# A change to a kernel

A Trainium2 kernel in Tile. Each change is traced through the code before it is run; then its result is given, and at the end why.

## The inputs

From the reference program:

~~~python
D_MODEL = 1024
BATCH = 1
SEQ = 1024
DEPTH = 2
CHUNK = 64
Q_BLOCK = 128
HEAD_DIM = 64
NEG_INF = -1e30
LN_EPS = 1e-5
RMS_EPS = 1e-6
MLA_HEADS = 8
MLA_Q_RANK = 384
MLA_KV_RANK = 256
MLA_NOPE = 64
MLA_ROPE = 32
MLA_V = 64
ROPE_THETA = 10000.0
SWA_HEADS = 8
SWA_KV_HEADS = 2
SWA_WINDOW = 128
SWA_LEFT_CHUNKS = SWA_WINDOW // CHUNK
FOX_HEADS = 8
CK_HEADS = 8
CK_LEFT_CHUNKS = 8
REL_MAX = 256
REL_TABLE = REL_MAX + CHUNK
D_FF = -(-8 * D_MODEL // (3 * 256)) * 256
DEEPNORM_ALPHA = (2 * DEPTH) ** 0.25
DEEPNORM_BETA = (8 * DEPTH) ** -0.25
AB_SPLITS = (MLA_Q_RANK, MLA_KV_RANK, MLA_ROPE, SWA_HEADS * HEAD_DIM, SWA_KV_HEADS * HEAD_DIM, SWA_KV_HEADS * HEAD_DIM)
CD_SPLITS = (FOX_HEADS * HEAD_DIM,) * 3 + (FOX_HEADS,) + (CK_HEADS * HEAD_DIM,) * 3
AB_MIX = MLA_HEADS * MLA_V + SWA_HEADS * HEAD_DIM
CD_MIX = (FOX_HEADS + CK_HEADS) * HEAD_DIM
kernel_name = 'hybrid_chunk_causal_mla_swa_fox_relpos_deepnorm'
_drawn_inputs = setup_inputs
def setup_inputs(seed: int = 0) -> dict:
    key = jax.random.key(seed)
    ks = jax.random.split(key, 20)
    ne, no = (DEPTH + 1) // 2, DEPTH // 2
    f32 = jnp.float32
    def normal(k, shape, scale):
        return jax.random.normal(k, shape, f32) * scale
    def gain(k, shape):
        return 1.0 + normal(k, shape, 0.02)
    return {
        'x': normal(ks[0], (BATCH, SEQ, D_MODEL), 1.0),
        'ab_w_in': normal(ks[1], (ne, D_MODEL, sum(AB_SPLITS)), D_MODEL ** -0.5),
        'ab_q_norm': gain(ks[2], (ne, MLA_Q_RANK)),
        'ab_w_uq': normal(ks[3], (ne, MLA_Q_RANK, MLA_HEADS * (MLA_NOPE + MLA_ROPE)), MLA_Q_RANK ** -0.5),
        'ab_kv_norm': gain(ks[4], (ne, MLA_KV_RANK)),
        'ab_w_ukv': normal(ks[5], (ne, MLA_KV_RANK, MLA_HEADS * (MLA_NOPE + MLA_V)), MLA_KV_RANK ** -0.5),
        'ab_sinks': normal(ks[6], (ne, SWA_HEADS), 0.5),
        'ab_w_out': normal(ks[7], (ne, AB_MIX, D_MODEL), DEEPNORM_BETA * AB_MIX ** -0.5),
        'cd_w_in': normal(ks[8], (no, D_MODEL, sum(CD_SPLITS)), D_MODEL ** -0.5),
        'cd_b_forget': jax.random.uniform(ks[9], (no, FOX_HEADS), dtype=f32, minval=1.0, maxval=5.0),
        'cd_rel_bias': normal(ks[10], (no, REL_TABLE, CK_HEADS), 0.2),
        'cd_w_out': normal(ks[11], (no, CD_MIX, D_MODEL), DEEPNORM_BETA * CD_MIX ** -0.5),
        'ln1_g': gain(ks[12], (DEPTH, D_MODEL)),
        'ln1_b': normal(ks[13], (DEPTH, D_MODEL), 0.02),
        'ffn_w_gate': normal(ks[14], (DEPTH, D_MODEL, D_FF), D_MODEL ** -0.5),
        'ffn_w_up': normal(ks[15], (DEPTH, D_MODEL, D_FF), D_MODEL ** -0.5),
        'ffn_w_down': normal(ks[16], (DEPTH, D_FF, D_MODEL), DEEPNORM_BETA * D_FF ** -0.5),
        'ln2_g': gain(ks[17], (DEPTH, D_MODEL)),
        'ln2_b': normal(ks[18], (DEPTH, D_MODEL), 0.02),
    }
def setup_inputs(seed=0):
    import zlib
    import numpy as np
    out = dict(_drawn_inputs(seed))
    spreads = {}
    factors = {'ab_q_norm': 8.0, 'ab_kv_norm': 8.0, 'ab_sinks': 74.785, 'cd_rel_bias': 8.0}
    for name, (base, spread) in spreads.items():
        noise = np.random.default_rng([zlib.crc32(name.encode()), seed]).standard_normal(out[name].shape)
        drawn = base * np.exp(spread * noise) if base else spread * noise
        out[name] = jnp.asarray(drawn.astype(out[name].dtype))
    for name, factor in factors.items():
        out[name] = (out[name] * factor).astype(out[name].dtype)
    return out
~~~

## The kernel

This version passes the check below. Parts that the changes do not touch are left out, as marked.

~~~python
import math
from contextlib import ExitStack
import numpy as np
import concourse.bass as bass
import concourse.tile as tile
from concourse import mybir
from concourse.masks import make_identity
from concourse._compat import with_exitstack
F32 = mybir.dt.float32
F32R = mybir.dt.float32r
AF = mybir.ActivationFunctionType
ALU = mybir.AluOpType
PSUM = bass.MemoryType.PSUM
DRAM = bass.MemoryType.DRAM
S = 1024
D = 1024
P = 128
KT = D // P
TT = S // P
HD = 64
FF = 2816
NF = FF // P
ALPHA = 4.0 ** 0.25
LN_EPS = 1e-5
RMS_EPS = 1e-6
NEG = -1e30
WC = 512
CFG = dict(gp=30, wrp=3, whp=6, sp=3, hp=6, bp=2, tp=11, pd=3, ps=2, pt=2, pv=1)
def fv(ap):
    return ap.bitcast(F32)
class Core:
    def __init__(self, ctx, tc):
        self.nc = nc = tc.nc
        self.tc = tc
        pool = lambda name, bufs, **kw: ctx.enter_context(tc.tile_pool(name=name, bufs=bufs, **kw))
        self.cp = pool("cp", 1)
        self.gp = pool("gp", CFG["gp"])
        self.wrp = pool("wrp", CFG["wrp"])
        self.whp = pool("whp", CFG["whp"])
        self.sp = pool("sp", CFG["sp"])
        self.hp = pool("hp", CFG["hp"])
        self.bp = pool("bp", CFG["bp"])
        self.tp = pool("tp", CFG["tp"])
        self.mp = pool("mp", 4)
        self.stp = pool("stp", 2)
        self.dp = pool("dp", 1, space=DRAM)
        self.pd = pool("pd", CFG["pd"], space=PSUM)
        self.ps = pool("ps", CFG["ps"], space=PSUM)
        self.pt = pool("pt", CFG["pt"], space=PSUM)
        self.pv = pool("pv", CFG["pv"], space=PSUM)
        self.n = 0
        self.wpool = True
        self.bank = 0
        self.ident = self.cp.tile([P, P], F32, name="ident")
        make_identity(nc, self.ident)
        self.mhalf = self.cp.tile([P, 1], F32, name="mhalf")
        nc.gpsimd.memset(self.mhalf, -0.5)
    def nm(self, s):
        self.n += 1
        return f"{s}_{self.n}"
    def g(self, dt=F32R):
        return self.gp.tile([P, 1024], dt, tag="g", name=self.nm("g"))
    def h(self, dt=F32R):
        return self.hp.tile([P, 1024], dt, tag="h", name=self.nm("h"))
    def w(self):
        return self.whp.tile([P, 2, WC], F32R, tag="wh", name=self.nm("wh"))
    def wflat(self):
        return self.w().rearrange("p l c -> p (l c)")
    def s(self):
        return self.sp.tile([P, 1024], F32, tag="s", name=self.nm("s"))
    def t(self):
        return self.tp.tile([P, 512], F32, tag="t", name=self.nm("t"))
    def b(self):
        return self.bp.tile([P, 1024], F32, tag="b", name=self.nm("b"))
    def m(self, w=1, tag="m"):
        return self.mp.tile([P, 8], F32, tag=tag, name=self.nm("m"))[:, 0:w]
    def psd(self):
        return self.pd.tile([P, 512], F32, tag="d", name=self.nm("pd"))
    def pss(self):
        return self.ps.tile([P, 512], F32, tag="s", name=self.nm("ps"))
    def pst(self):
        return self.pt.tile([P, 512], F32, tag="t", name=self.nm("pt"))
    def psv(self):
        return self.pv.tile([P, 512], F32, tag="v", name=self.nm("pv"))
    def split(self, hi, lo, src):
        self.nc.scalar.copy(hi, src)
        self.nc.vector.tensor_tensor(lo, src, fv(hi), op=ALU.subtract)
    def weight(self, src, cols, hl=None):
        raw = self.wrp.tile([P, WC], F32, tag="wr", name=self.nm("wr"))[:, 0:cols]
        if hl is None:
            hl = self.w()
        hl = hl[:, :, 0:cols]
        self.nc.sync.dma_start(raw, src)
        if self.wpool:
            self.nc.scalar.copy(hl[:, 0, :], raw)
            self.nc.gpsimd.tensor_tensor(hl[:, 1, :], raw, fv(hl[:, 0, :]), op=ALU.subtract)
        else:
            self.split(hl[:, 0, :], hl[:, 1, :], raw)
        return hl
    def ftile(self, src, tile=lambda: None):
        return [self.weight(src[i], 512, tile()) for i in range(2)]
    def mm3(self, out, stat, mov, first, last, more=False):
        for i, (a, c) in enumerate(((0, 0), (0, 1), (1, 0))):
            self.nc.tensor.matmul(out, stat[a], mov[c], start=first and i == 0, stop=last and i == 2, skip_group_check=more)
    def fproj(self, ws, xt, half):
        out = self.psd()
        for k in range(KT):
            hl = ws[k // 4]
            c = (k % 4) * P
            self.mm3(out, (hl[:, 0, c : c + P], hl[:, 1, c : c + P]), self.feat(xt, k, half), k == 0, k == KT - 1)
        return out
    def load_row_bcast(self, ap):
        t = self.b()
        self.nc.sync.dma_start(t, ap.partition_broadcast(P))
        return t
    def rstd(self, var, eps):
        r = self.m()
        self.nc.gpsimd.tensor_scalar(r, var, 1.0, eps, op0=ALU.mult, op1=ALU.add)
        r2 = self.m(1, "r2")
        self.nc.gpsimd.tensor_tensor(r2, r, self.mhalf, op=ALU.pow)
        return r2
    def ln_stats(self, y):
        nc = self.nc
        st = self.stp.tile([P, 2, 6], F32, tag="st", name=self.nm("st"))
        for i in range(2):
            nc.vector.bn_stats(st[:, i, :], y[:, i * 512 : i * 512 + 512])
        mv = self.m(2, "mv")
        nc.vector.bn_aggr(mv, st)
        return mv, self.rstd(mv[:, 1:2], LN_EPS)
    def ln_turn(self, y, xt, tt):
        nc = self.nc
        for q in range(2):
            p = self.pst()
            for k in range(4):
                c = (q * 4 + k) * P
                nc.tensor.transpose(p[:, k * P : k * P + P], y[:, c : c + P], self.ident)
            o = slice(tt % 4 * P, tt % 4 * P + P)
            for k in range(2):
                hi, lo = (x[q * 2 + k][tt // 4][:, :, o] for x in xt)
                self.split(hi, lo, p[:, k * 256 : k * 256 + 256].rearrange("p (k c) -> p k c", k=2))
    def ln_pipe(self, y, g, b, turn, done, short=(), sums=None):
        st = {}
        nc = self.nc
        def stats(i):
            if sums is None:
                mv, r = self.ln_stats(y[i])
                return mv[:, 0:1], -1.0, r
            ns = self.m(1, "ns")
            nc.vector.tensor_scalar(ns, sums[i][:, 0:1], sums[i][:, 1:2], -1.0 / D, op0=ALU.add, op1=ALU.mult)
            sq = self.m(1, "sq")
            nc.scalar.activation(self.h(F32), y[i], AF.Square, bias=ns, accum_out=sq)
            r = self.m()
            nc.gpsimd.tensor_scalar(r, sq, 1.0 / D, LN_EPS, op0=ALU.mult, op1=ALU.add)
            r2 = self.m(1, "r2")
            nc.gpsimd.tensor_tensor(r2, r, self.mhalf, op=ALU.pow)
            return ns, 1.0, r2
        def push(i):
            if 0 <= i - 1 < TT and i - 1 not in short:
                yt = y[i - 1]
                mean, sign, r = st[i - 1]
                nm = self.m(1, "nm")
                nc.vector.scalar_tensor_tensor(nm, mean, sign, r, op0=ALU.mult, op1=ALU.mult)
                nc.scalar.activation(yt, yt, AF.Identity, bias=nm, scale=r)
                nc.vector.tensor_tensor(yt, yt, g, op=ALU.mult)
            if i < TT:
                st[i] = stats(i)
            if i in short:
                yt = y[i]
                mean, sign, r = st[i]
                for op, s, row in ((ALU.subtract if sign < 0 else ALU.add, mean, g), (ALU.mult, r, b)):
                    for o in (slice(0, 512), slice(512, D)):
                        nc.vector.scalar_tensor_tensor(yt[:, o], yt[:, o], s, row[:, o], op0=op,
                                                       op1=ALU.mult if row is g else ALU.add)
                        if row is b:
                            done(i, yt[:, o], o)
            z = i - 2
            if 0 <= z < TT and z not in short:
                nc.vector.tensor_tensor(y[z], y[z], b, op=ALU.add)
                done(z, y[z])
                if turn is not None:
                    turn(z)
            if turn is not None and i - 1 in short:
                turn(i - 1)
        return push
    def new_xt(self):
        return [[[self.g().rearrange("p (k c) -> p k c", k=2) for _ in range(2)] for _ in range(KT // 2)] for _ in range(2)]
    @staticmethod
    def feat(xt, k, half):
        return tuple(x[k // 2][half][:, k % 2, :] for x in xt)
    @staticmethod
    def feat_tt(xt, k, tt):
        o = slice(tt % 4 * P, tt % 4 * P + P)
        return tuple(x[k // 2][tt // 4][:, k % 2, o] for x in xt)
    def blocks(self):
        return {}
    def block(self, xb, name):
        if name not in xb:
            homes = {"b22": (self.h, self.h), "t4": (self.h, self.g)}.get(name, (self.g, self.g))
            xb[name] = [[x().rearrange("p (k c) -> p k c", k=2) for _ in range(2)] for x in homes]
        return xb[name]
    def turn_block(self, xb, name, src, tt):
        self.bank = (self.bank + 1) % 4
        p = (self.pst, self.psv, self.pst, self.psd)[self.bank]()
        for k in range(4):
            self.nc.tensor.transpose(p[:, k * P : k * P + P], src[:, k * P : k * P + P], self.ident)
        o = slice(tt % 4 * P, tt % 4 * P + P)
        hi, lo = self.block(xb, name)
        for k in range(2):
            self.split(hi[k][:, :, o], lo[k][:, :, o], p[:, k * 256 : k * 256 + 256].rearrange("p (k c) -> p k c", k=2))
    def turn_blocks(self, y, xb):
        def turn(tt):
            for i in range(2):
                self.turn_block(xb, f"b{i + 1}{1 + tt // 4}", y[tt][:, i * 512 : i * 512 + 512], tt)
        return turn
    def turn_sums(self, xr_scr, xb, tt):
        nc = self.nc
        a, b = slice(0, 512), slice(512, D)
        x, z = (self.s() if tt % 2 == 0 else self.b() for _ in range(2))
        for r, i in ((x, tt - 4), (z, tt)):
            nc.sync.dma_start(r, xr_scr[i * P : i * P + P, :])
        t1, t2, t3 = (self.t() for _ in range(3))
        for name, o, p, q in (("t1", t1, z[:, a], x[:, a]), ("t2", t2, z[:, b], t1),
                              ("t3", t3, z[:, b], z[:, a]), ("t4", t2, x[:, b], t2)):
            nc.vector.tensor_tensor(o, p, q, op=ALU.subtract)
            self.turn_block(xb, name, o, tt)
    def ffn(self, xb, y, xr_scr, wgu, wd, lng, lnb, turn_next, done, scr):
        half = NF // 2
        lo, hi = slice(0, 512), slice(512, 1024)
        ops = [{} for _ in range(half)]
        for j in range(half):
            for n in ("a11", "a12", "a22", "s1", "s2", "s3", "s4", "t1", "t2", "t3", "t4"):
                ops[j][n] = scr(n, [P, 512])
            b = lambda i, o: wd[(j + i * half) * P : (j + i * half + 1) * P, o]
            ops[j].update(b11=b(0, lo), b12=b(0, hi), b21=b(1, lo), b22=b(1, hi))
        self.gate_up(xb, xr_scr, wgu, ops)
        return self.down(y, xr_scr, ops, lng, lnb, turn_next, done)
    def hilo(self, src, hl):
        self.split(hl[:, 0], hl[:, 1], src)
        return hl
    def gate_up(self, xb, xr_scr, wgu, ops):
        nc = self.nc
        half = NF // 2
        order = [j + i * half for j in range(half) for i in range(2)]
        big = lambda: self.g().rearrange("p (l c) -> p l c", l=2)
        add = lambda o, x, z: nc.vector.tensor_tensor(o, x, z, op=ALU.add)
        sub = lambda o, x, z: nc.vector.tensor_tensor(o, x, z, op=ALU.subtract)
        def load(f, i, j):
            raw = self.wrp.tile([P, WC], F32, tag="wr", name=self.nm("wr"))
            nc.sync.dma_start(raw, wgu[2 * f + i, j])
            return raw
        def prep(f, w):
            a11, a21, a22 = load(f, 0, 0), load(f, 1, 0), load(f, 1, 1)
            st = self.s()
            sa, sb = st[:, 0:512], st[:, 512:1024]
            w["a11"] = self.hilo(a11, self.w())
            add(sa, a21, a22)
            w["s1"] = self.hilo(sa, big())
            sub(sa, sa, a11)
            w["s2"] = self.hilo(sa, big())
            sub(sb, a11, a21)
            a12 = load(f, 0, 1)
            w["a12"] = self.hilo(a12, self.w())
            w["s3"] = self.hilo(sb, big())
            w["a22"] = self.hilo(a22, self.w())
            sub(sa, a12, sa)
            w["s4"] = self.hilo(sa, big())
            return w
        def down_sums(j):
            o = ops[j]
            r1, r2 = self.g(F32), self.g(F32)
            b11, b12, b21, b22 = (r[:, c] for r in (r1, r2) for c in (slice(0, 512), slice(512, 1024)))
            for t, n in ((b11, "b11"), (b12, "b12"), (b21, "b21"), (b22, "b22")):
                nc.sync.dma_start(t, o[n])
            sub(b11, b12, b11)
            sub(b12, b22, b12)
            sub(b22, b22, b11)
            sub(b21, b21, b22)
            for t, n in ((b11, "t1"), (b12, "t3"), (b22, "t2"), (b21, "t4")):
                nc.gpsimd.dma_start(o[n], t)
        kept = {}
        def hidden(f, h0, h1):
            o = ops[f % half]
            put = lambda n, t: nc.gpsimd.dma_start(o[n], t)
            if f < half:
                kept[f] = h0, h1
                put("a11", h0)
                s3 = self.t()
                sub(s3, h0, h1)
                put("s3", s3)
                return
            a11, a21 = kept.pop(f - half)
            put("a12", h0)
            put("a22", h1)
            add(a21, a21, h1)
            put("s1", a21)
            sub(a11, a21, a11)
            put("s2", a11)
            s4 = self.t()
            sub(s4, h0, a11)
            put("s4", s4)
        def product(p, w, name, first=True):
            hi, lo = self.block(xb, name)
            for k in range(4):
                c = slice(k * P, k * P + P)
                self.mm3(p, (w[:, 0, c], w[:, 1, c]), (hi[k // 2][:, k % 2], lo[k // 2][:, k % 2]), first and k == 0, k == 3, not first)
        def head(w):
            p1 = self.psd()
            product(p1, w["a11"], "b11")
            u = self.t()
            nc.scalar.copy(u, p1)
            return p1, u
        def gate0(w, p1):
            product(p1, w["a12"], "b21", first=False)
            g = self.t()
            nc.scalar.activation(g, p1, AF.Silu)
            return g
        def m6(w, u):
            p = self.pss()
            product(p, w["s2"], "t2")
            nc.vector.tensor_tensor(u, p, u, op=ALU.add)
        def tail(f, w, u, g):
            p = self.pst()
            product(p, w["s3"], "t3")
            u3 = self.t()
            nc.vector.tensor_tensor(u3, p, u, op=ALU.add)
            p5 = self.psd()
            product(p5, w["s1"], "t1")
            c22 = self.t()
            nc.vector.tensor_tensor(c22, p5, u3, op=ALU.add)
            p = self.pss()
            product(p, w["a22"], "t4")
            nc.vector.tensor_tensor(u3, p, u3, op=ALU.add)
            nc.vector.tensor_tensor(u3, u3, g, op=ALU.mult)
            product(p5, w["s4"], "b22", first=False)
            nc.vector.tensor_tensor(u, p5, u, op=ALU.add)
            nc.scalar.activation(u, u, AF.Silu)
            nc.vector.tensor_tensor(c22, c22, u, op=ALU.mult)
            hidden(f, u3, c22)
        def plain(p, w, i, half):
            b = [f"b{k}{1 + half}" for k in (1, 2)]
            product(p, w[f"a{i}1"], b[0])
            product(p, w[f"a{i}2"], b[1], first=False)
        def plain_half(w, half):
            p = self.psd()
            plain(p, w, 1, half)
            g = self.t()
            nc.scalar.activation(g, p, AF.Silu)
            p = self.pss()
            plain(p, w, 2, half)
            nc.vector.tensor_tensor(g, p, g, op=ALU.mult)
            return g
        pw = [{f"a{i + 1}{j + 1}": self.hilo(load(f, i, j), tile()) for i in range(2) for j in range(2)}
              for f, tile in zip(order, (self.w, big))]
        h0 = [plain_half(w, 0) for w in pw]
        h1 = plain_half(pw[0], 1)
        self.turn_sums(xr_scr, xb, 4)
        hidden(order[0], h0[0], h1)
        self.turn_sums(xr_scr, xb, 5)
        h1 = plain_half(pw[1], 1)
        nxt = prep(order[2], {})
        self.turn_sums(xr_scr, xb, 6)
        hidden(order[1], h0[1], h1)
        self.turn_sums(xr_scr, xb, 7)
        down_sums(0)
        for i, f in enumerate(order):
            if i < 2:
                continue
            w = nxt
            if i + 1 < NF:
                nxt = prep(order[i + 1], {})
            p1, u = head(w)
            m6(w, u)
            g = gate0(w, p1)
            if i % 2 == 1:
                down_sums(i // 2)
            tail(f, w, u, g)
    def down(self, y, xr_scr, ops, lng, lnb, turn_next, done):
        nc = self.nc
        n = NF // 2
        lo, hi = slice(0, 512), slice(512, 1024)
        add = lambda o, x, z: nc.vector.tensor_tensor(o, x, z, op=ALU.add)
        def parts(j, a, b, homes=None):
            raw = self.g(F32)
            nc.sync.dma_start(raw[:, lo], ops[j][a])
            nc.sync.dma_start(raw[:, hi], ops[j][b])
            h, l = (next(homes) if homes else self.wflat() for _ in range(2))
            self.split(h, l, raw)
            return h, l
        def mms(p, op, mt, first, last, more=False):
            h, l = op
            c = slice(mt * P, mt * P + P)
            self.mm3(p, (h[:, c], l[:, c]), (h[:, hi], l[:, hi]), first, last, more)
        def product(p, a, b, first=True, m=n):
            for j in range(m):
                op = parts(j, a, b)
                for mt in range(4):
                    mms(p[mt], op, mt, first and j == 0, j == n - 1, not first)
        bank_a = lambda: [self.psd(), self.psd(), self.psd(), self.psv()]
        bank_b = lambda: [self.pss(), self.pss(), self.pst(), self.pst()]
        pa, pb = bank_a(), bank_b()
        product(pa, "a11", "b11")
        us = [self.s() for _ in range(2)]
        u = [us[mt // 2][:, mt % 2 * 512 : mt % 2 * 512 + 512] for mt in range(4)]
        for mt in range(4):
            nc.scalar.copy(u[mt], pa[mt])
        product(pb, "s1", "t1")
        for tt in range(TT):
            y[tt] = self.g(F32)
            nc.sync.dma_start(y[tt], xr_scr[tt * P : tt * P + P, :])
            nc.scalar.mul(y[tt], y[tt], ALPHA)
        for mt in range(4):
            add(y[4 + mt][:, hi], pb[mt], y[4 + mt][:, hi])
        product(pa, "a12", "b21", first=False)
        for mt in range(4):
            add(y[mt][:, lo], pa[mt], y[mt][:, lo])
        product(pb, "s4", "b22", first=False)
        for mt in range(4):
            add(y[mt][:, hi], pb[mt], y[mt][:, hi])
        push = self.ln_pipe(y, self.load_row_bcast(lng), self.load_row_bcast(lnb), turn_next, done, (TT - 2, TT - 1))
        pa = bank_a()
        product(pa, "s2", "t2")
        for mt in range(4):
            add(u[mt], pa[mt], u[mt])
            add(y[mt][:, hi], u[mt], y[mt][:, hi])
        pb = bank_b()
        kept = 4
        homes = iter([self.h() for _ in range(6)] + [self.s().bitcast(F32R), self.g()])
        product(pb, "s3", "t3")
        last = [parts(j, "a22", "t4", homes) for j in range(n - kept, n)]
        for mt in range(4):
            push(mt)
        for mt in range(4):
            add(u[mt], pb[mt], u[mt])
            add(y[4 + mt][:, hi], u[mt], y[4 + mt][:, hi])
            add(y[4 + mt][:, lo], u[mt], y[4 + mt][:, lo])
        pa = bank_a()
        product(pa, "a22", "t4", m=n - kept)
        for mt in range(4):
            for j in range(kept):
                mms(pa[mt], last[j], mt, False, j == kept - 1)
            add(y[4 + mt][:, lo], pa[mt], y[4 + mt][:, lo])
            push(4 + mt)
        return push
class Row:
    def __init__(self, weight, pre, a, n, t, v, m):
        self.weight, self.pre, self.stages = weight, pre, (a, n, t, v, m)
def nop():
    pass
def chain(jobs):
    ready = jobs[0][0]()
    for i, (_, body) in enumerate(jobs):
        now, ready = ready, jobs[i + 1][0]() if i + 1 < len(jobs) else None
        yield from body(now)
def drain(gen):
    for _ in gen:
        pass
class Mixers(Core):
    def stream(self, groups):
        live = []
        def step(new, pump):
            if new is not None:
                live.insert(0, [new, 0])
                new.stages[0]()
            for age in (1, 2, 3, 4):
                if age == 2:
                    pump(0.5)
                for r in live:
                    if r[1] == age:
                        r[0].stages[age]()
            pump(1.0)
            for r in live:
                r[1] += 1
            while live and live[-1][1] > 4:
                live.pop()
        for make, fill, cost in groups:
            rows = make()
            total = sum(r.weight for r in rows)
            spent, due = [0.0], [0.0]
            def pump_to(x):
                while spent[0] < x:
                    c = next(fill, None)
                    if c is None:
                        spent[0] = float("inf")
                    else:
                        spent[0] += c
            for i, r in enumerate(rows):
                if i == 0:
                    r.pre()
                if i + 2 < len(rows):
                    rows[i + 2].pre()
                base, part = due[0], cost * r.weight / total
                step(r, lambda f: pump_to(base + part * f))
                due[0] = base + part
            if make is not groups[-1][0]:
                drain(fill)
        for _ in range(5):
            step(None, lambda f: None)
        drain(fill)
    def fproj_steps(self, ws, xt, half, nk, evac):
        out = self.psd()
        o = slice(half * 512, half * 512 + 512)
        for k in range(nk):
            hl = ws[k // 4]
            c = (k % 4) * P
            self.mm3(out, (hl[:, 0, c : c + P], hl[:, 1, c : c + P]), self.feat(xt, k, half), k == 0, k == nk - 1)
            if k % 2 == 1:
                yield 1.3
        evac(out, o)
        yield 0.0
    def tok_steps(self, xt, tt, ws, n, evac):
        p = self.psd()[:, 0:n]
        nk = len(ws)
        for k in range(nk):
            self.mm3(p, self.feat_tt(xt, k, tt), ws[k], k == 0, k == nk - 1)
            if k % 2 == 1:
                yield 6 * n / 2400.0
        evac(p, tt)
        yield 0.0
    def out_weights(self, wo, kts, j0, j1, tile):
        ws = []
        for j in range(j0, j1):
            n, k = j // 4, kts[j % 4]
            ws.append(self.weight(wo[k * P : k * P + P, n * 512 : n * 512 + 512], 512, tile().rearrange("p (l c) -> p l c", l=2)))
        return ws
    def out_proj(self, o_scr, x_src, ws, kts, y, push=None, more=None, sums=None):
        nc = self.nc
        load = lambda tt: self.weight(o_scr[tt, :, kts[0] : kts[-1] + 1, :].rearrange("p k c -> p (k c)"), 512)
        nxt = load(0)
        if more is not None:
            ws = ws + more()
        for tt in range(TT):
            oh, nxt = nxt, load(tt + 1) if tt + 1 < TT else None
            if x_src is not None:
                nc.sync.dma_start(y[tt], x_src[tt * P : tt * P + P, :])
            for n in range(2):
                o = slice(n * 512, n * 512 + 512)
                p = self.psd()
                for i in range(4):
                    c = slice(i * P, i * P + P)
                    w = ws[n * 4 + i]
                    self.mm3(p, (oh[:, 0, c], oh[:, 1, c]), (w[:, 0], w[:, 1]), i == 0, i == 3)
                    if i % 2 == 1:
                        yield 1.3
                if x_src is not None:
                    nc.vector.scalar_tensor_tensor(y[tt][:, o], y[tt][:, o], ALPHA, p, op0=ALU.mult, op1=ALU.add)
                else:
                    if n == 0:
                        sums[tt] = self.m(2, "sm")
                    nc.vector.tensor_tensor_reduce(out=y[tt][:, o], in0=p, in1=y[tt][:, o], scale=1.0, scalar=0.0,
                                                   op0=ALU.add, op1=ALU.add, accum_out=sums[tt][:, n : n + 1])
            if push is not None:
                push(tt)
    def attention_rows(self, pre, qk, bias, vt, scale, lo_kb, store):
        nc = self.nc
        rows = []
        for j in range(TT // 2):
            pair = {}
            for qi in range(2):
                rows.append(self.attention_row(pre if j + qi == 0 else nop, qk, bias, vt, scale, lo_kb, store, j, qi, pair))
        return rows
    def attention_row(self, pre, qk, bias, vt, scale, lo_kb, store, j, qi, pair):
        nc = self.nc
        i = 2 * j + qi
        first, last = lo_kb(2 * j), 2 * j + 1
        k0 = lo_kb(i)
        nkb = i - k0 + 1
        w = nkb * P
        st = {}
        def a():
            sb = st["s"] = self.s()
            cuts = [0, w] if w <= 512 else [0, ((nkb + 1) // 2) * P, w]
            m = -3.0e38
            for x, y in zip(cuts[:-1], cuts[1:]):
                p = self.pss()[:, 0 : y - x]
                qk(p, i, k0 * P + x, y - x)
                m0, m = m, self.m(1, "mx")
                in1 = bias(i, k0 * P + x, y - x, w - x)
                nc.vector.tensor_tensor_reduce(out=sb[:, x:y], in0=p, in1=in1, scale=1.0, scalar=m0,
                                               op0=ALU.add, op1=ALU.max, accum_out=m)
            neg = self.m(1, "neg")
            nc.vector.tensor_scalar(neg, m, -scale, 1.0, op0=ALU.mult, op1=ALU.mult)
            sm = st["sm"] = self.m(1, "sm")
            nc.scalar.activation(sb[:, 0:w], sb[:, 0:w], AF.Exp, bias=neg, scale=scale, accum_out=sm)
        def n():
            sb, rc = st["s"], self.m(1, "rc")
            nc.vector.reciprocal(rc, st["sm"])
            nc.gpsimd.tensor_scalar(sb[:, 0:w], sb[:, 0:w], rc, 1.0, op0=ALU.mult, op1=ALU.mult)
        def t():
            sb = st["s"]
            for g in range(first // 4, last // 4 + 1):
                if g not in pair:
                    pair[g] = [self.h().rearrange("p (k q) -> p k q", q=256) for _ in range(2)]
                b0, b1 = max(4 * g, k0), min(4 * g + 4, i + 1)
                z0, z1 = max(4 * g, first), min(4 * g + 4, last + 1)
                q = slice(qi * P, qi * P + P)
                for zz in ((z0, min(b0, z1)), (max(b1, z0), z1)):
                    if zz[1] > zz[0]:
                        for x in pair[g]:
                            nc.gpsimd.memset(fv(x[:, zz[0] - 4 * g : zz[1] - 4 * g, q]), 0.0)
                if b1 <= b0:
                    continue
                tp = self.pst()
                for kb in range(b0, b1):
                    nc.tensor.transpose(tp[:, (kb - b0) * P : (kb - b0) * P + P],
                                        sb[:, (kb - k0) * P : (kb - k0) * P + P], self.ident)
                src = tp[:, 0 : (b1 - b0) * P].rearrange("p (k q) -> p k q", q=P)
                dst = slice(b0 - 4 * g, b1 - 4 * g)
                self.split(pair[g][0][:, dst, q], pair[g][1][:, dst, q], src)
        def v():
            pv = st["pv"] = self.psv()[:, 0:256]
            c = 0
            for kb in range(first, last + 1):
                for l in range(2):
                    nc.tensor.matmul(pv, vt(kb), pair[kb // 4][l][:, kb % 4, :], start=c == 0,
                                     stop=c == 2 * (last + 1 - first) - 1)
                    c += 1
        def m():
            self.merge(st["pv"], 256, lambda o: store(j * 256, o), scale != 1.0)
        return Row(1.0 + nkb, pre, a, n, t, v if qi else nop, m if qi else nop)
    def merge(self, pv, w, store, spare=False):
        t = self.t()
        self.nc.scalar.copy(t[0:HD, 0:w], pv[HD:P])
        o = self.t()
        if spare:
            self.nc.scalar.copy(o[0:HD, 0:w], pv[0:HD])
            self.nc.gpsimd.tensor_tensor(o[0:HD, 0:w], o[0:HD, 0:w], t[0:HD, 0:w], op=ALU.add)
        else:
            self.nc.vector.tensor_tensor(o[0:HD, 0:w], pv[0:HD], t[0:HD, 0:w], op=ALU.add)
        store(o[0:HD, 0:w])
    def o_dst(self, o_scr, kt, row, q0, nq):
        a = o_scr[q0 // P : q0 // P + nq // P, row : row + HD, kt, :]
        return a.rearrange("t p c -> p t c")
    def qk64(self, qt, ql, kt):
        nc = self.nc
        def f(p, i, c, w):
            q = slice(i * P, i * P + P)
            nc.tensor.matmul(p, qt[:, q], kt[:, c : c + w], start=True, stop=False)
            nc.tensor.matmul(p, ql[:, q], kt[:, c : c + w], start=False, stop=True)
        return f
    def pair_jobs(self, xt, wqk, i0, out, open_ln=None):
        nc = self.nc
        tiles = {}
        def q_evac(p, o):
            if "q" not in tiles:
                tiles["q"] = out["q"] = [self.g() for _ in range(4)]
                for ql, r in zip(tiles["q"][2:], (0, HD)):
                    nc.gpsimd.memset(fv(ql[HD - r : P - r, :]), 0.0)
            for t, ql, r in zip(tiles["q"][:2], tiles["q"][2:], (0, HD)):
                nc.scalar.mul(t[r : r + HD, o], p[r : r + HD], 0.125)
                nc.sync.dma_start(fv(t[HD - r : P - r, o]), fv(t[r : r + HD, o]))
                nc.vector.scalar_tensor_tensor(ql[r : r + HD, o], p[r : r + HD], 0.125, fv(t[r : r + HD, o]),
                                               op0=ALU.mult, op1=ALU.subtract)
        def k_evac(p, o):
            if "k" not in tiles:
                tiles["k"] = out["k"] = [self.g() for _ in range(2)]
            for t, r in zip(tiles["k"], (0, HD)):
                nc.scalar.copy(t[r : r + HD, o], p[r : r + HD])
                nc.vector.tensor_tensor(t[HD - r : P - r, o], p[r : r + HD], fv(t[r : r + HD, o]), op=ALU.subtract)
        def body(evac):
            def f(ws):
                for half in range(2):
                    yield from self.fproj_steps(ws, xt, half, KT, evac)
            return f
        if open_ln is not None:
            def both(ws):
                for half in range(2):
                    yield from self.fproj_steps(ws[0], xt, half, KT, q_evac)
                    yield from self.fproj_steps(ws[1], xt, half, KT, k_evac)
                    if half == 0:
                        open_ln(TT)
                        open_ln(TT + 1)
            return [(lambda: (self.ftile(wqk[i0]), self.ftile(wqk[i0 + 1])), both)]
        return [(lambda: self.ftile(wqk[i0]), body(q_evac)), (lambda: self.ftile(wqk[i0 + 1]), body(k_evac))]
    def v_jobs(self, xt, load, out):
        def evac(p, tt):
            if tt % 4 == 0:
                for q in range(2):
                    out.setdefault(q, []).append(self.g().rearrange("p (t h d) -> p t h d", t=4, h=2))
            for q in range(2):
                t = out[q][tt // 4][:, tt % 4]
                self.split(t[:, :, 0:HD], t[:, :, HD:P], p[:, q * P : q * P + P].rearrange("p (h d) -> p h d", d=HD))
        def body(ws):
            for tt in range(TT):
                yield from self.tok_steps(xt, tt, ws, 256, evac)
        return [(load, body)]
    def v_weights(self, src, nchunk):
        ws = [self.weight(src[i], 512) for i in range(nchunk)]
        return [(w[:, 0, c : c + 256], w[:, 1, c : c + 256]) for w in ws for c in (0, 256)]
    def mixer_cd(self, xt, wqk, wv, wf, bf, relb, o_scr, c_scr, out_early, open_ln):
# ... lines 690 to 692 left out
        def proj(n):
            jobs = []
            if n % 2 == 0:
                g = n // 2
                jobs += self.v_jobs(xt, lambda: self.v_weights(wv[g * 4 : g * 4 + 4], 4), vs[g])
            return self.pair_jobs(xt, wqk, 2 * n, qk[n], open_ln if n == 0 else None) + jobs
        def gate(w):
            st["cq"] = self.forget_gate(xt, w, bf, c_scr)
            yield 0.0
        first = proj(0)
        drain(chain(first[:1] + [(lambda: self.weight(wf, 64), gate)] + first[1:]))
        def make(n):
            def rows():
                typ, pair = n // 4, n % 4
                r = []
                for hh in range(2):
                    head = pair * 2 + hh
                    bt = {}
                    if typ == 0:
                        def pre(bt=bt, head=head):
                            bt[0] = self.b()
                            nc.sync.dma_start(bt[0], c_scr[head : head + 1, :].partition_broadcast(P))
                        bias = self.fox_bias(bt, st["cq"], head)
                        lo = lambda i: 0
                    else:
                        def pre(bt=bt, head=head):
                            bt[0] = self.b()
                            nc.sync.dma_start(bt[0][:, 0:640], relb[head])
                            nc.gpsimd.memset(bt[0][0:HD, 576:640], NEG)
                            nc.gpsimd.memset(bt[0][HD:P, 0:HD], NEG)
# ... lines 723 to 730 left out
            return rows
        cost = lambda n: 34.0 if n == 7 else 20.8 + (20.8 if n % 2 == 1 else 0.0)
        self.stream([(make(n), chain(proj(n + 1)) if n < 7 else out_early(), cost(n)) for n in range(8)])
    def fox_bias(self, bt, cq, head):
        nc = self.nc
        def f(i, c, w, rest):
            t = self.t()[:, 0:w]
            if c + w < (i + 1) * P:
                nc.scalar.activation(t, bt[0][:, c : c + w], AF.Identity, bias=cq[:, i, head : head + 1], scale=-1.0)
            else:
                nc.gpsimd.tensor_scalar(t, bt[0][:, c : c + w], -1.0, cq[:, i, head : head + 1], op0=ALU.mult, op1=ALU.add)
                nc.gpsimd.affine_select(out=t[:, w - P : w], in_=t[:, w - P : w], pattern=[[-1, P]],
                                        compare_op=ALU.is_ge, fill=NEG, base=0, channel_multiplier=1)
            return t
        return f
    def forget_gate(self, xt, w, bf, c_scr):
        nc = self.nc
        z = self.cp.tile([P, 8, 8], F32, name="fz")
        bfb = self.cp.tile([P, 8], F32, name="bfb")
# ... lines 750 to 756 left out
        t = self.pst()
        for tt in range(TT):
            nc.tensor.transpose(t[:, tt * 8 : tt * 8 + 8], fT[0:8, tt * P : tt * P + P], self.ident[0:8, 0:8])
        nc.vector.tensor_tensor(z, t[:, 0:64].rearrange("p (t h) -> p t h", h=8),
# ... lines 761 to 789 left out
        cq = self.cp.tile([P, 8, 8], F32, name="cq")
        t = self.pst()
        for tt in range(TT):
            nc.tensor.transpose(t[:, tt * 8 : tt * 8 + 8], cT[0:8, tt * P : tt * P + P], self.ident[0:8, 0:8])
        nc.vector.tensor_copy(cq, t[:, 0:64].rearrange("p (t h) -> p t h", h=8))
        return cq
    def swa_kv(self, xt, wqs, sinks, w):
        nc = self.nc
        sk = self.cp.tile([P, 8], F32, name="sk")
        nc.sync.dma_start(sk, sinks.partition_broadcast(P))
        nsk = self.cp.tile([P, 8], F32, name="nsk")
# ... lines 801 to 830 left out
        def evac(pr):
            def f(p, o):
                if len(out) < 2 * pr + 2:
                    out.extend(self.g() for _ in range(2))
                for z in range(2):
                    t = out[pr * 2 + z]
                    pz = p[z * HD : z * HD + HD]
                    nc.scalar.mul(t[hr, o], pz, 0.125)
                    nc.vector.scalar_tensor_tensor(t[lr, o], pz, 0.125, fv(t[hr, o]), op0=ALU.mult, op1=ALU.subtract)
            return f
        def body(pr):
            def f(ws):
                for half in range(2):
                    yield from self.fproj_steps(ws, xt, half, KT, evac(pr))
            return f
        return [(lambda pr=pr: self.ftile(wqs[2 + g * 2 + pr]), body(pr)) for pr in range(2)]
    def swa_rows(self, g, qs, swab, o_scr):
        bt = {}
        def pre():
            bt[0] = self.b().rearrange("p (h k) -> p h k", k=256)
            self.nc.sync.dma_start(bt[0], swab[g])
        return [self.swa_row(g, i, qs, bt, pre if i == 0 else nop, o_scr) for i in range(TT)]
    def swa_row(self, g, i, qs, bt, pre, o_scr):
        nc = self.nc
# ... lines 855 to 861 left out
        def a():
            sb = st["s"] = self.s().rearrange("p (h k) -> p h k", k=256)
            mx = self.m(4, "mx")
            for hp in range(2):
                p = self.pss().rearrange("p (h k) -> p h k", k=256)
                for z in range(2):
                    h = hp * 2 + z
                    nc.tensor.matmul(p[:, z, 0:kw], qs[h][:, q], kk[g][:, ks], start=True, stop=False)
                    nc.tensor.matmul(p[:, z, 0:kw], qs[h][:, q], kl[g][:, ks], start=False, stop=True)
                for z in range(2):
                    h = hp * 2 + z
# ... lines 873 to 882 left out
        def n():
            sb, es, sm, rc = st["s"], st["es"], st["sm"], self.m(4, "rc")
            nc.vector.tensor_tensor(sm, sm, es, op=ALU.add)
            nc.vector.reciprocal(rc, sm)
            for h in range(4):
                nc.gpsimd.tensor_scalar(sb[:, h, 0:kw], sb[:, h, 0:kw], rc[:, h : h + 1], 1.0, op0=ALU.mult, op1=ALU.mult)
        def t():
            sb = st["s"]
            pt = st["pt"] = [self.h().rearrange("p (k c) -> p k c", c=512) for _ in range(2)]
            for kb in range(nkb):
                tp = self.pst()
                for h in range(4):
                    nc.tensor.transpose(tp[:, h * P : h * P + P], sb[:, h, kb * P : kb * P + P], self.ident)
                self.split(pt[0][:, kb, :], pt[1][:, kb, :], tp)
        def v():
            pv = st["pv"] = self.psv()
            for kb in range(nkb):
                for l in range(2):
                    nc.tensor.matmul(pv, vs[g][:, k0 + kb, :], st["pt"][l][:, kb, :],
                                     start=kb + l == 0, stop=kb == nkb - 1 and l == 1)
        def m():
            def store(o):
                ov = o.rearrange("d (a b q) -> d b a q", a=2, b=2)
                for par in range(2):
                    nc.sync.dma_start(o_scr[i, par * HD : par * HD + HD, 4 + g * 2 : 6 + g * 2, :], ov[:, par])
            self.merge(st["pv"], 512, store)
        return Row(1.0, pre, a, n, t, v, m)
    def latent_jobs(self, xt, wcq, wkv, rope_t, cq_scr, kv_scr, kr_scr):
        nc = self.nc
        tab = self.cp.tile([P, 2, 8, 16], F32, name="ropet")
        nc.sync.dma_start(tab, rope_t)
        def weights(src, cols):
            hl = [self.weight(src[k], cols, None if k < 4 else self.g().rearrange("p (l c) -> p l c", l=2)) for k in range(KT)]
            return [(w[:, 0], w[:, 1]) for w in hl]
        def kv_evac(p, tt):
# ... lines 918 to 927 left out
            self.rms_store(p[:, 0:256], 256, kv_scr[tt])
            pend.append((kp, tt))
            if len(pend) > 1:
                kr_out()
        def kr_out():
            kp, tt = pend.pop(0)
            t = self.pst()[:, 0:P]
            nc.tensor.transpose(t, kp[:, 0:P], self.ident)
            kt = self.t().bitcast(F32R).rearrange("p (l c) -> p l c", l=2)[:, :, 0:P]
            self.split(kt[:, 0], kt[:, 1], t)
            for l in range(2):
                nc.sync.dma_start(kr_scr[l, :, tt * P : tt * P + P], fv(kt[:, l]))
        pend = []
        def cq_body(ws):
            for tt in range(TT):
                yield from self.tok_steps(xt, tt, ws, 384, lambda p, tt: self.rms_store(p, 384, cq_scr[tt]))
        def kv_body(ws):
            for tt in range(TT):
                yield from self.tok_steps(xt, tt, ws, 288, kv_evac)
            kr_out()
        return [(lambda: weights(wcq, 384), cq_body), (lambda: weights(wkv, 288), kv_body)]
    def rms_store(self, p, n, dst):
        nc = self.nc
        c = self.t()[:, 0:n]
        ss = self.m(1, "ss")
        nc.scalar.activation(c, p, AF.Square, accum_out=ss)
        r = self.m()
        nc.gpsimd.tensor_scalar(r, ss, 1.0 / n, RMS_EPS, op0=ALU.mult, op1=ALU.add)
        r2 = self.m(1, "r2")
        nc.gpsimd.tensor_tensor(r2, r, self.mhalf, op=ALU.pow)
        nc.vector.tensor_scalar(c, p, r2, 1.0, op0=ALU.mult, op1=ALU.mult)
        nc.sync.dma_start(dst, c)
    def mla(self, cq_scr, kv_scr, kr_scr, qr_scr, gains, wuq, wuk, wuv, rope_f, o_scr):
        nc = self.nc
        gn = self.cp.tile([P, 5], F32, name="gains")
# ... lines 963 to 966 left out
        def prep():
# ... lines 968 to 971 left out
            ckt = st["ck"] = [[pairs()] for _ in range(2)]
            for tt in range(TT):
                c = self.g(F32)
                nc.sync.dma_start(c[:, 0:384], cq_scr[tt])
# ... lines 976 to 991 left out
            for half in range(2):
                pp = []
                for i in range(2):
                    yield from self.fproj_steps(w[i], cqt, half, 3, lambda p, o: pp.append(p))
                o = slice(half * 512, half * 512 + 512)
                for r, (a, b, op) in enumerate(((cs, sn, ALU.subtract), (sn, cs, ALU.add))):
# ... lines 998 to 1006 left out
        def pair_jobs(n):
            def body(key, nk, rope):
                def f(w):
                    ct = st["c" + key]
                    dst = qk[n][key] = [[self.g() for _ in range(2)] for _ in range(2)]
                    rope(dst)
                    def evac(p, o):
                        for z in range(2):
                            r = slice(z * HD, z * HD + HD)
                            self.split(dst[z][0][r, o], dst[z][1][r, o], p[r])
                    for half in range(2):
                        yield from self.fproj_steps([w], ct, half, nk, evac)
                return f
            def q_rope(d):
                for l in range(2):
                    for r in range(2):
                        src = qr_scr[l, r, n * 32 : n * 32 + 32, :]
                        nc.sync.dma_start(fv(d[0][l][HD + r * 32 : HD + r * 32 + 32, :]), src)
                        nc.sync.dma_start(fv(d[1][l][r * 32 : r * 32 + 32, :]), src)
            def k_rope(d):
                for l in range(2):
                    nc.sync.dma_start(fv(d[0][l][HD:P, :]), kr_scr[l, HD:P, :])
                    nc.sync.dma_start(fv(d[1][l][0:HD, :]), kr_scr[l, 0:HD, :])
            jobs = [(lambda: self.weight(wuq[n], 384), body("q", 3, q_rope)), (lambda: self.weight(wuk[n], 256), body("k", 2, k_rope))]
            if n % 2 == 0:
                g = n // 2
                def v_body(ws):
                    return self.v_jobs(st["ck"], None, vs[g])[0][1](ws)
                jobs.append((lambda: self.v_weights(wuv[g : g + 1], 1), v_body))
            return jobs
        def make(n):
            def rows():
                r = []
                if not zb:
                    zb.append(self.b())
                    nc.gpsimd.memset(zb[0][:, 0:640], 0.0)
                    nc.gpsimd.memset(zb[0][0:HD, 576:640], NEG)
                for hh in range(2):
                    def f(p, i, c, w, q=qk[n]["q"][hh], k=qk[n]["k"][hh]):
                        self.mm3(p, (q[0][:, i * P : i * P + P], q[1][:, i * P : i * P + P]),
                                 (k[0][:, c : c + w], k[1][:, c : c + w]), True, True)
                    bias = lambda i, c, w, rest: zb[0][:, 640 - w : 640] if rest == w else zb[0][:, 0:w]
                    vt = lambda kb, v=vs[n // 2][n % 2], hh=hh: v[kb // 4][:, kb % 4, hh, :]
                    dst = lambda q0, o, hh=hh: nc.sync.dma_start(self.o_dst(o_scr, n, hh * HD, q0, 256),
# ... lines 1051 to 1055 left out
    def mixer_ab(self, xt, w0, a, scr, o_scr, out_early):
        cq_scr, kv_scr = scr("cq_scr", [TT, P, 384]), scr("kv_scr", [TT, P, 256])
        kr_scr, qr_scr = scr("kr_scr", [2, P, S]), scr("qr_scr", [2, 2, P, S])
        self.swa_kv(xt, a["ab_f"], a["sinks"], w0)
# ... lines 1060 to 1062 left out
        def fill0():
            yield from chain(self.latent_jobs(xt, a["ab_cq"], a["ab_kv"], a["rope_t"], cq_scr, kv_scr, kr_scr)
                             + self.swa_q_jobs(1, xt, a["ab_f"], q1))
        def fill1():
            yield from prep()
            yield from chain(pair_jobs(0))
        groups = [(lambda: self.swa_rows(0, q0, a["swab"], o_scr), fill0(), 76.0),
                  (lambda: self.swa_rows(1, q1, a["swab"], o_scr), fill1(), 38.0)]
        for n in range(4):
            groups.append((make(n), chain(pair_jobs(n + 1)) if n < 3 else out_early(), (13.0, 18.2, 13.0, 34.0)[n]))
        self.stream(groups)
@with_exitstack
def tile_hybrid_trunk(ctx, tc, x, xT, ab_f, ab_cq, ab_kv, uq, uk, uv, gains, sinks, ab_wo, cd_f, cd_v, cd_wf, bf, relb, cd_wo,
# ... lines 1076 to 1078 left out
    scr = lambda name, shape: c.dp.tile(shape, F32, name=c.nm(name))
# ... lines 1080 to 1091 left out
    for layer in range(layers):
        o_scr = scr(f"o_scr{layer}", [TT, P, KT, P])
        y = [None] * TT
        wo = cd_wo if layer else ab_wo
        early, late = ([0, 1, 2, 3], [4, 5, 6, 7]) if layer else ([4, 5, 6, 7], [0, 1, 2, 3])
        late_ws = []
        def out_early(y=y, o_scr=o_scr, x_src=x_src, wo=wo, early=early, late=late, late_ws=late_ws):
            y[:] = [c.g(F32) for _ in range(TT)]
            yield from c.out_proj(o_scr, x_src, c.out_weights(wo, early, 0, 8, c.g), early, y)
            late_ws.extend(c.out_weights(wo, late, 0, 5, c.g))
        if layer == 0:
            c.mixer_ab(xt, w0, a, scr, o_scr, out_early)
        else:
            c.mixer_cd(xt, cd_f, cd_v, cd_wf, bf, relb, o_scr, scr("c_scr", [8, S]), out_early, open_ln)
        xr_scr = scr(f"xr_scr{layer}", [S, D])
        xb = c.blocks()
        lng, lnb = c.load_row_bcast(ln1g[layer]), c.load_row_bcast(ln1b[layer])
        sums = {}
        push = c.ln_pipe(y, lng, lnb, c.turn_blocks(y, xb), lambda tt, yt, o=slice(0, D), xr_scr=xr_scr: nc.gpsimd.dma_start(xr_scr[tt * P : tt * P + P, o], yt), (3, TT - 1), sums)
        drain(c.out_proj(o_scr, None, late_ws, late, y, push, lambda: c.out_weights(wo, late, 5, 8, lambda: c.s().bitcast(F32R)), sums))
        push(TT)
        push(TT + 1)
        y2 = [None] * TT
        if layer == layers - 1:
            done = lambda tt, yt, o=slice(0, D): nc.sync.dma_start(out[tt * P : tt * P + P, o], yt)
            xt = turn = x_src = None
        else:
            x_src = scr("x_scr", [S, D])
            done = lambda tt, yt, o=slice(0, D), x_scr=x_src: nc.gpsimd.dma_start(x_scr[tt * P : tt * P + P, o], yt)
            made = []
            def turn(tt, made=made, y2=y2):
                if not made:
                    made.append(c.new_xt())
                c.ln_turn(y2[tt], made[0], tt)
        open_ln = c.ffn(xb, y2, xr_scr, wgu[layer], wd[layer], ln2g[layer], ln2b[layer], turn, done, scr)
        if turn is not None:
            xt = made[0]
    open_ln(TT)
    open_ln(TT + 1)
def _ftiles(w):
    k, f = w.shape
    n = max(1, k // 512)
    return w.reshape(n, k // P // n, P, f // P, P).transpose(3, 0, 2, 1, 4).reshape(f // P, n, P, k // n)
def _rows(w, per):
    k, f = w.shape
    return w.reshape(k // P // per, per, P, f).transpose(0, 2, 1, 3).reshape(k // P // per, P, per * f)
def _layout(i):
# ... lines 1139 to 1185 left out
    r["rope_f"] = np.stack([np.tile(t.T, (8, 1)) for t in (cos, sin)])
    return r
_ARGS = ["x", "xT", "ab_f", "ab_cq", "ab_kv", "uq", "uk", "uv", "gains", "sinks", "ab_wo", "cd_f", "cd_v", "cd_wf", "bf", "relb",
         "cd_wo", "ln1g", "ln1b", "wgu", "wd", "ln2g", "ln2b", "swab", "rope_t", "rope_f"]
def kernel(**inputs):
# ... lines 1191 to 1195 left out
    for name in _ARGS:
        v = np.ascontiguousarray(lay[name])
        arrays[f"in_{name}"] = v
        args.append(nc.dram_tensor(f"in_{name}", v.shape, mybir.dt.from_np(v.dtype), kind="ExternalInput").ap())
    args.append(nc.dram_tensor("out_x", (S, D), F32, kind="ExternalOutput").ap())
    with tile.TileContext(nc, schedule_with_timeline_sim=True) as tc:
        tile_hybrid_trunk(tc, *args)
    r = _run(nc, [arrays], core_ids=[0])
    return r.results[0]["out_x"].reshape(1, S, D)
~~~

## The check

Each version is built for the chip and then run in the instruction-level simulator with its race detector on. The run must end, and the outputs must be finite and agree with the reference within bounds. A version can fail by a data race, a semaphore race, a deadlock, NaN or inf, wrong values, a read of memory that it has not written, or a refusal by the build. The simulator fills memory that was never written with NaN and refuses most reads of bytes that still belong to an earlier tile. Tile gives a tile its slot at its first write; tiles of one tag take their slots in the order in which the code first writes them, while other ready work may be reordered; a deadlock over slots is found when the kernel is built.

## Change 1, to the kernel above

~~~diff
--- before.py
+++ after.py
@@ -390,8 +390,9 @@
             h, l = op
             c = slice(mt * P, mt * P + P)
             self.mm3(p, (h[:, c], l[:, c]), (h[:, hi], l[:, hi]), first, last, more)
-        def product(p, a, b, first=True, m=n):
+        def product(p, a, b, first=True, m=n, between=lambda j: None):
             for j in range(m):
+                between(j)
                 op = parts(j, a, b)
                 for mt in range(4):
                     mms(p[mt], op, mt, first and j == 0, j == n - 1, not first)
@@ -416,7 +417,9 @@
         product(pb, "s4", "b22", first=False)
         for mt in range(4):
             add(y[mt][:, hi], pb[mt], y[mt][:, hi])
-        push = self.ln_pipe(y, self.load_row_bcast(lng), self.load_row_bcast(lnb), turn_next, done, (TT - 2, TT - 1))
+        turns = []
+        put_off = None if turn_next is None else lambda tt: turns.append(lambda: turn_next(tt))
+        push = self.ln_pipe(y, self.load_row_bcast(lng), self.load_row_bcast(lnb), put_off, done, (2, 3, 6, 7))
         pa = bank_a()
         product(pa, "s2", "t2")
         for mt in range(4):
@@ -434,12 +437,14 @@
             add(y[4 + mt][:, hi], u[mt], y[4 + mt][:, hi])
             add(y[4 + mt][:, lo], u[mt], y[4 + mt][:, lo])
         pa = bank_a()
-        product(pa, "a22", "t4", m=n - kept)
+        product(pa, "a22", "t4", m=n - kept, between=lambda j: turns.pop(0)() if turns and j % 2 == 1 else None)
         for mt in range(4):
             for j in range(kept):
                 mms(pa[mt], last[j], mt, False, j == kept - 1)
             add(y[4 + mt][:, lo], pa[mt], y[4 + mt][:, lo])
             push(4 + mt)
+            while turns:
+                turns.pop(0)()
         return push
 class Row:
     def __init__(self, weight, pre, a, n, t, v, m):
~~~

### Trace

1. The hunks.
   - Hunk 1: `product` in `down` gains `between`, called before `parts(j, a, b)`. It touches program order only.
   - Hunk 2: `turns = []` and a wrapper `put_off` replace `turn_next` in `ln_pipe`; `short` goes from (6, 7) to (2, 3, 6, 7). It touches `y[2]`, `y[3]`, the `m` tags, and the call of every `ln_turn`.
   - Hunk 3: the "a22"/"t4" product pops a deferred turn at odd `j`; after each `push(4 + mt)` the list is drained. It touches `pst` banks and the 16 `g` tiles of `new_xt`.

2. `between` defaults to `lambda j: None`, so the other products keep their order. For the last one `m=n - kept` is 11 - 4 = 7, so `j` runs 0..6 and the odd trips are 1, 3, 5. At most three turns run there.

3. Does the wrapper capture a late value? `put_off` is `lambda tt: turns.append(lambda: turn_next(tt))`; `tt` is the parameter of each call, so each entry holds its own number. In layer 1 `turn` is None, so `put_off` is None and `turn is not None` guards both call sites.

4. Pushes by hand, short = (2, 3, 6, 7).
   - push(0): stats of 0. push(1): `y[0]` scaled, stats of 1.
   - push(2): `y[1]` scaled; stats of 2, `y[2]` finished in halves; z = 0 gets `b`, `done`, turn 0 queued.
   - push(3): `i - 1 not in short` skips row 2; `y[3]` finished; z = 1 completed, turn 1 queued; then turn 2 queued through `i - 1 in short`.
   - The product runs turns 0, 1, 2 at j = 1, 3, 5.
   - push(4): stats of 4, z = 2 skipped, turn 3 queued and drained. push(5): row 4 scaled, stats of 5, z = 3 skipped.
   - push(6): row 5 scaled, row 6 finished, z = 4 completed, turn 4. push(7): row 7 finished, z = 5 completed, turns 5 and 6; all drained.

   Each row is normalised once, and its data is final before its turn.

5. Are the short rows' numbers right? `ln_stats` gives sign -1.0, so the first op is `ALU.subtract` of the mean then multiply by `g`; the second multiplies by `r` and adds `b`. That is the same affine result. `done` takes `o` in both layers. The operands are all SBUF on VectorE, starting at partition 0.

6. Could the moved turns starve a pool? `ln_turn` takes `pst`, two slots. Their previous holders are `pb[2]` and `pb[3]`, last read by `add(u[mt], pb[mt], u[mt])`, written before the product. `bank_a` holds only `psd` and `psv`. In `gp`, 8 rows of `y`, 1 home and 16 of `new_xt` make 25 of 30, leaving five for the `raw` tiles, each freed by its DMAs and `split`. No cycle appears.

7. Stats tiles: `mv` and `r2` of row 4 are read at push(5) before the stats of 5; with 4 slots per tag nothing is overtaken. Short rows use theirs within their own push.

8. What of turn 7? It is queued by push(8): z = 6 is short, and `i - 1 in short` holds for 7, so `turn(7)` is called. push(8) is not in `down`, which ends at push(7) and `return push`. It is `open_ln(TT)` in `pair_jobs`'s `both`, called after half 0 of Q and K in layer 1.

9. Before the change that call ran `c.ln_turn(y2[7], made[0], 7)` directly. Now it calls `put_off(7)`, which only appends. The drains of `turns` are `between` and `while turns:`, both inside `down`, which has returned. push(9) has z = 7, short, and i - 1 = 8, not short; it runs nothing. So the lambda for row 7 is never called.

10. Who else writes those bytes? `ln_turn` with tt = 7 writes `x[q * 2 + k][1][:, :, 384:512]` of hi and lo. The turns for 4, 5, 6 cover columns 0:384 of the half-1 tiles. No other printed line writes `made[0]`.

11. Who reads them? After `open_ln`, `both` goes to half = 1: `fproj_steps` takes `self.feat(xt, k, half)`, that is `x[k // 2][1][:, k % 2, :]`, all 512 columns, as the moving operand. Columns 384:512 were not written for this tile. Its `g` slot was used many times before, so the bytes still belong to an earlier tile; in a fresh slot they would be NaN. `tok_steps` with tt = 7 would read them too.

12. Weighing: rows, pools and banks close. The missing turn of row 7 between layers 0 and 1 is certain on every schedule, and its first consumer is the half-1 Q projection of layer 1. The left-out part of `tile_hybrid_trunk` does not alter the printed `open_ln` binding or `xt = made[0]`. The forecast is a refused read of unwritten or stale tile bytes in `fproj_steps`, before any wrong value reaches the output.

Verdict before the run: it reads memory that it has not written, or goes out of bounds (chance of passing: 3 in 100).

### Result

The version read memory that it had not written, or went out of bounds.

~~~text
RuntimeError: Attempt to read data for sbuf tensor g_2463_11463 (id: 1762) accessed memory that's potentially conflicting with
  - g_2415_11233 (line 62, id: 1718)
~~~

## Trying a fix

Steps 8 to 11 found it: row 7's turn is queued after the drains. The refused tile `g_2463_11463` is likely a half-1 tile of `new_xt`; `g_2415_11233` is the conflicting earlier tile. The function that `down` returns must drain `turns`, which also keeps the deferral.

~~~diff
--- before.py
+++ after.py
@@ -446,5 +446,9 @@
             while turns:
                 turns.pop(0)()
-        return push
+        def finish(i):
+            push(i)
+            while turns:
+                turns.pop(0)()
+        return finish
 class Row:
     def __init__(self, weight, pre, a, n, t, v, m):
~~~

`open_ln(TT)` now runs `push(8)` and drains the queued turn of row 7, so columns 384:512 are written before the half-1 projections read them. In layer 1 `turns` stays empty. No tile is added, and `gp` keeps 25 of 30 slots for long-lived tiles. The remaining risk is a slot cycle from turns 0 to 2 moved into the product, which the failed run did not show at build; it is small. Chance of passing: 93 in 100.

The patched version passed the check.

The pass confirms that draining the queue in the returned `finish` brings row 7's write back before half 1 reads it; the patched version was not run on a chip. The patch cures the fault and gives up nothing of the change: turns 0, 1 and 2 stay in the product. That the refused tile is a half-1 tile of `new_xt` stays likely. No hunk was tested alone.

## Why change 1 failed

The rule that decides it, that the simulator refuses most reads of bytes that still belong to an earlier tile, comes from the check. Before the change, `turn(7)` inside push(8) called `ln_turn` at once, so the write preceded half 1, which `both` reaches only after `open_ln(TT)`. By the code, a chip would be harmed too, multiplying leftover bytes as the last 128 tokens' features (not run).

The trace in hindsight. The forecast was right, by the right cause. Steps 8 and 9 decided it, and they hold. Recounted: 11 - 4 = 7 trips, odd ones 1, 3, 5; turns 0, 1, 2 there; 3, 4, 5, 6 drained later; 8 + 1 + 16 = 25 of 30 `g` slots. Of the two outcomes in step 11, an earlier tile's bytes or NaN, the message points to the first. A deadlock over slots is found at the build, and the failed version got as far as a refused read, so step 6's finding of no cycle already held there; the patched version keeps the same pools and the same early turns and passes. Step 12 leaned on the partly left out `tile_hybrid_trunk` only for lines that are printed.

To carry over. When a callback is changed from running at once to being queued, list every caller, including calls made through a returned function such as `push`, and check that each queued call is drained after its append and before the first read of what that call writes.
